# A fixed-address SBUF view laid over the existing buffers, with an early ScalarE write through it

A Trainium2 kernel in raw Bass, reviewed for correctness before it was run.

## The reference

~~~python
import math
import jax, jax.numpy as jnp
from jax import lax
import numpy as np
D_MODEL = 1024
BATCH = 1
SEQ = 512
DEPTH = 1
GRID_W = 64
CTX_LEN = 256
RET_HEADS = 4
RET_DK = D_MODEL // RET_HEADS
RET_DV = 2 * D_MODEL // RET_HEADS
RET_CHUNK = 128
DIFF_DH = 64
DIFF_HEADS = D_MODEL // (2 * DIFF_DH)
DIFF_DV = 2 * DIFF_DH
Q_BLOCK = 128
N_EXPERTS = 32
TOP_K = 4
D_FF = D_MODEL
SWIGLU_LIMIT = 7.0
SWIGLU_ALPHA = 1.702
MOE_BLOCK = 128
ROPE_BASE = 10000.0
EPS = 1e-6
RET_QK_W = RET_HEADS * RET_DK
RET_V_W = RET_HEADS * RET_DV
DIFF_QK_W = DIFF_HEADS * 2 * DIFF_DH
DIFF_V_W = DIFF_HEADS * DIFF_DV
IN_SPLITS = (RET_QK_W, RET_QK_W, RET_V_W, RET_V_W, DIFF_QK_W, DIFF_QK_W, DIFF_V_W, D_MODEL, D_MODEL)
IN_COLS = sum(IN_SPLITS)
kernel_name = "hybrid_retention_diffattn_moe_dit_block"
def _rmsnorm(x, g):
    xf = x.astype(jnp.float32)
    y = xf * lax.rsqrt(jnp.mean(xf * xf, axis=-1, keepdims=True) + EPS)
    return (y * g.astype(jnp.float32)).astype(x.dtype)
def _modulate(h, shift, scale):
    return h * (1.0 + scale) + shift
def _rope_axis(x, pos):
    half = x.shape[-1] // 2
    inv = ROPE_BASE ** (-jnp.arange(half, dtype=jnp.float32) / half)
    ang = pos.astype(jnp.float32)[:, None] * inv[None, :]
    cos, sin = jnp.cos(ang), jnp.sin(ang)
    x1 = x[..., :half].astype(jnp.float32)
    x2 = x[..., half:].astype(jnp.float32)
    return jnp.concatenate([x1 * cos - x2 * sin, x1 * sin + x2 * cos], axis=-1).astype(x.dtype)
def _rope_2d(x, row, col):
    d2 = x.shape[-1] // 2
    return jnp.concatenate([_rope_axis(x[..., :d2], row), _rope_axis(x[..., d2:], col)], axis=-1)
def _project(h, w_in):
    p = h @ w_in
    return jnp.split(p, np.cumsum(IN_SPLITS)[:-1].tolist(), axis=-1)
def _ret_heads(t, d):
    b, l, _ = t.shape
    return t.reshape(b, l, RET_HEADS, d).transpose(0, 2, 1, 3).astype(jnp.float32)
def _retention_scan(q, k, v, log_gamma, s0):
    b, h, l, _ = q.shape
    dv = v.shape[-1]
    n = l // RET_CHUNK
    def chunks(t):
        return t.reshape(b, h, n, RET_CHUNK, t.shape[-1]).transpose(2, 0, 1, 3, 4)
    j = jnp.arange(RET_CHUNK, dtype=jnp.float32)
    diff = j[:, None] - j[None, :]
    lg = log_gamma.astype(jnp.float32)
    decay_in = jnp.where(diff >= 0, jnp.exp(lg[:, None, None] * jnp.maximum(diff, 0.0)), 0.0)
    q_decay = jnp.exp(lg[:, None] * (j + 1.0))[:, :, None]
    k_decay = jnp.exp(lg[:, None] * (RET_CHUNK - 1.0 - j))[:, :, None]
    chunk_decay = jnp.exp(lg * RET_CHUNK)[:, None, None]
    def step(s, qkv):
        qc, kc, vc = qkv
        inner = jnp.einsum('bhid,bhjd->bhij', qc, kc) * decay_in
        o = jnp.einsum('bhij,bhjv->bhiv', inner, vc) + jnp.einsum('bhid,bhdv->bhiv', qc * q_decay, s)
        s = chunk_decay * s + jnp.einsum('bhjd,bhjv->bhdv', kc * k_decay, vc)
        return s, o
    s_fin, o = lax.scan(step, s0, (chunks(q), chunks(k), chunks(v)))
    return o.transpose(1, 2, 0, 3, 4).reshape(b, h, l, dv), s_fin
def _retention_bidir(q, k, v, log_g_fwd, log_g_bwd, s0_fwd, s0_bwd):
    o_f, s_f = _retention_scan(q, k, v, log_g_fwd, s0_fwd)
    flip = lambda t: t[:, :, ::-1]
    o_b, s_b = _retention_scan(flip(q), flip(k), flip(v), log_g_bwd, s0_bwd)
    return o_f + flip(o_b), s_f, s_b
def _diff_qk(t, g, row, col):
    b, l, _ = t.shape
    t = _rmsnorm(t.reshape(b, l, DIFF_HEADS, 2, DIFF_DH), g).transpose(0, 2, 3, 1, 4)
    if row is not None:
        t = _rope_2d(t, row, col)
    return t[:, :, 0], t[:, :, 1]
def _diff_attend(q1, q2, k1, k2, v, lam):
    scale = DIFF_DH ** -0.5
    s1 = jnp.einsum('bhqd,bhkd->bhqk', q1, k1).astype(jnp.float32) * scale
    s2 = jnp.einsum('bhqd,bhkd->bhqk', q2, k2).astype(jnp.float32) * scale
    a = jax.nn.softmax(s1, axis=-1) - lam * jax.nn.softmax(s2, axis=-1)
    return jnp.einsum('bhqk,bhkv->bhqv', a.astype(v.dtype), v)
def _diff_attend_blocks(q1, q2, k1, k2, v, lam):
    b, h, l, dh = q1.shape
    nb = l // Q_BLOCK
    blk = lambda t: t.reshape(b, h, nb, Q_BLOCK, dh).transpose(2, 0, 1, 3, 4)
    o = lax.map(lambda qq: _diff_attend(qq[0], qq[1], k1, k2, v, lam), (blk(q1), blk(q2)))
    return o.transpose(1, 2, 0, 3, 4).reshape(b, h, l, v.shape[-1])
def _moe(h, router_w, router_b, w1, b1, w2, b2):
    b, l, d = h.shape
    xt = h.reshape(-1, d)
    t = xt.shape[0]
    logits = (xt @ router_w + router_b).astype(jnp.float32)
    top_val, top_idx = lax.top_k(logits, TOP_K)
    gate = jax.nn.softmax(top_val, axis=-1)
    p = t * TOP_K
    expert_flat = top_idx.reshape(-1)
    order = jnp.argsort(expert_flat)
    sorted_e = expert_flat[order]
    counts = jnp.bincount(expert_flat, length=N_EXPERTS)
    padded = (counts + MOE_BLOCK - 1) // MOE_BLOCK * MOE_BLOCK
    pad_end = jnp.cumsum(padded)
    pad_start = pad_end - padded
    cnt_start = jnp.cumsum(counts) - counts
    dest = pad_start[sorted_e] + jnp.arange(p, dtype=jnp.int32) - cnt_start[sorted_e]
    n_blocks = -(-p // MOE_BLOCK) + N_EXPERTS
    rows = n_blocks * MOE_BLOCK
    row_tok = jnp.full((rows,), t, dtype=jnp.int32).at[dest].set((order // TOP_K).astype(jnp.int32))
    row_gate = jnp.zeros((rows,), jnp.float32).at[dest].set(gate.reshape(-1)[order])
    block_e = jnp.minimum(jnp.searchsorted(pad_end, jnp.arange(n_blocks) * MOE_BLOCK, side='right'),
                          N_EXPERTS - 1)
    x_pad = jnp.concatenate([xt, jnp.zeros((1, d), xt.dtype)], axis=0)
    xb = x_pad[row_tok].reshape(n_blocks, MOE_BLOCK, d)
    def expert_block(args):
        xblk, e = args
        hh = xblk @ w1[e] + b1[e]
        glu = jnp.minimum(hh[:, :D_FF], SWIGLU_LIMIT)
        lin = jnp.clip(hh[:, D_FF:], -SWIGLU_LIMIT, SWIGLU_LIMIT)
        act = glu * jax.nn.sigmoid(SWIGLU_ALPHA * glu) * (lin + 1.0)
        return act @ w2[e] + b2[e]
    yb = lax.map(expert_block, (xb, block_e)).reshape(rows, d)
    y = jax.ops.segment_sum(yb * row_gate[:, None].astype(yb.dtype), row_tok, num_segments=t + 1)[:t]
    return y.reshape(b, l, d)
def _layer(x, ctx, c, c_ctx, row, col, layer_idx, need_ctx_out,
           norm1_g, norm2_g, w_mod, b_mod, w_in, ret_decay_logit, ret_norm_g,
           diff_q_norm_g, diff_k_norm_g, diff_lambda, diff_norm_g,
           w_br_ret, w_br_diff, w_out, router_w, router_b, exp_w1, exp_b1, exp_w2, exp_b2):
    b, l, d = x.shape
    mod_l = (jax.nn.silu(c) @ w_mod + b_mod)[:, None, :]
    mod_c = (jax.nn.silu(c_ctx) @ w_mod + b_mod)[None, None, :]
    sh_a, sc_a, g_a, sh_f, sc_f, g_f = jnp.split(mod_l, 6, axis=-1)
    csh_a, csc_a, cg_a, csh_f, csc_f, cg_f = jnp.split(mod_c, 6, axis=-1)
    hl = _modulate(_rmsnorm(x, norm1_g), sh_a, sc_a)
    hc = _modulate(_rmsnorm(ctx, norm1_g), csh_a, csc_a)
    rq, rk, rv, rg, dq, dk, dv, ga, gb = _project(hl, w_in)
    crq, crk, crv, crg, cdq, cdk, cdv, cga, cgb = _project(hc, w_in)
    log_g = jax.nn.log_sigmoid(ret_decay_logit.astype(jnp.float32))
    qs = RET_DK ** -0.5
    lq = _rope_2d(_ret_heads(rq, RET_DK) * qs, row, col)
    lk = _rope_2d(_ret_heads(rk, RET_DK), row, col)
    lv = _ret_heads(rv, RET_DV)
    cq = _ret_heads(crq, RET_DK) * qs
    ck = _ret_heads(crk, RET_DK)
    cv = _ret_heads(crv, RET_DV)
    s0 = jnp.zeros((b, RET_HEADS, RET_DK, RET_DV), jnp.float32)
    ret_c, s_f, s_b = _retention_bidir(cq, ck, cv, log_g[0], log_g[1], s0, s0)
    ret_l, _, _ = _retention_bidir(lq, lk, lv, log_g[0], log_g[1], s_f, s_b)
    def ret_branch(o, gate):
        y = _rmsnorm(o, ret_norm_g[:, None, :])
        y = y.transpose(0, 2, 1, 3).reshape(o.shape[0], o.shape[2], RET_V_W).astype(gate.dtype)
        return (y * jax.nn.silu(gate)) @ w_br_ret
    lambda_init = 0.8 - 0.6 * math.exp(-0.3 * layer_idx)
    lp = diff_lambda.astype(jnp.float32)
    lam = jnp.exp(jnp.sum(lp[0] * lp[1])) - jnp.exp(jnp.sum(lp[2] * lp[3])) + lambda_init
    lq1, lq2 = _diff_qk(dq, diff_q_norm_g, row, col)
    lk1, lk2 = _diff_qk(dk, diff_k_norm_g, row, col)
    cq1, cq2 = _diff_qk(cdq, diff_q_norm_g, None, None)
    ck1, ck2 = _diff_qk(cdk, diff_k_norm_g, None, None)
    lvd = dv.reshape(b, l, DIFF_HEADS, DIFF_DV).transpose(0, 2, 1, 3)
    cvd = cdv.reshape(b, ctx.shape[1], DIFF_HEADS, DIFF_DV).transpose(0, 2, 1, 3)
    k1_all = jnp.concatenate([ck1, lk1], axis=2)
    k2_all = jnp.concatenate([ck2, lk2], axis=2)
    v_all = jnp.concatenate([cvd, lvd], axis=2)
    diff_l = _diff_attend_blocks(lq1, lq2, k1_all, k2_all, v_all, lam)
    def diff_branch(o):
        y = _rmsnorm(o, diff_norm_g) * (1.0 - lambda_init)
        y = y.transpose(0, 2, 1, 3).reshape(o.shape[0], o.shape[2], DIFF_V_W)
        return y @ w_br_diff
    def merge(yr, yd, gate_r, gate_d):
        return (jax.nn.sigmoid(gate_r) * yr + jax.nn.sigmoid(gate_d) * yd) @ w_out
    x_new = x + g_a * merge(ret_branch(ret_l, rg), diff_branch(diff_l), ga, gb)
    x_new = x_new + g_f * _moe(_modulate(_rmsnorm(x_new, norm2_g), sh_f, sc_f),
                               router_w, router_b, exp_w1, exp_b1, exp_w2, exp_b2)
    if need_ctx_out:
        diff_c = _diff_attend(cq1, cq2, ck1, ck2, cvd, lam)
        ctx = ctx + cg_a * merge(ret_branch(ret_c, crg), diff_branch(diff_c), cga, cgb)
        ctx = ctx + cg_f * _moe(_modulate(_rmsnorm(ctx, norm2_g), csh_f, csc_f),
                                router_w, router_b, exp_w1, exp_b1, exp_w2, exp_b2)
    return x_new, ctx
def setup_inputs(seed: int = 0) -> dict:
    key = jax.random.key(seed)
    ks = jax.random.split(key, 32)
    f32 = jnp.float32
    nrm = lambda k, shape, s: jax.random.normal(k, shape, f32) * s
    decay_base = jnp.asarray(np.log(2.0 ** (5 + np.arange(RET_HEADS)) - 1.0), f32)
    return {
        "x": nrm(ks[0], (BATCH, SEQ, D_MODEL), 1.0),
        "c": nrm(ks[1], (BATCH, D_MODEL), 1.0),
        "ctx": nrm(ks[2], (BATCH, CTX_LEN, D_MODEL), 1.0),
        "c_ctx": nrm(ks[3], (D_MODEL,), 1.0),
        "norm1_g": 1.0 + nrm(ks[4], (DEPTH, D_MODEL), 0.1),
        "norm2_g": 1.0 + nrm(ks[5], (DEPTH, D_MODEL), 0.1),
        "w_mod": nrm(ks[6], (DEPTH, D_MODEL, 6 * D_MODEL), 0.5 * D_MODEL ** -0.5),
        "b_mod": nrm(ks[7], (DEPTH, 6 * D_MODEL), 0.02),
        "w_in": nrm(ks[8], (DEPTH, D_MODEL, IN_COLS), D_MODEL ** -0.5),
        "ret_decay_logit": decay_base[None, None, :] + nrm(ks[9], (DEPTH, 2, RET_HEADS), 0.1),
        "ret_norm_g": 1.0 + nrm(ks[10], (DEPTH, RET_HEADS, RET_DV), 0.1),
        "diff_q_norm_g": 1.0 + nrm(ks[11], (DEPTH, DIFF_DH), 0.1),
        "diff_k_norm_g": 1.0 + nrm(ks[12], (DEPTH, DIFF_DH), 0.1),
        "diff_lambda": nrm(ks[13], (DEPTH, 4, DIFF_DH), 0.1),
        "diff_norm_g": 1.0 + nrm(ks[14], (DEPTH, DIFF_DV), 0.1),
        "w_br_ret": nrm(ks[15], (DEPTH, RET_V_W, D_MODEL), RET_V_W ** -0.5),
        "w_br_diff": nrm(ks[16], (DEPTH, DIFF_V_W, D_MODEL), DIFF_V_W ** -0.5),
        "w_out": nrm(ks[17], (DEPTH, D_MODEL, D_MODEL), D_MODEL ** -0.5),
        "router_w": nrm(ks[18], (DEPTH, D_MODEL, N_EXPERTS), D_MODEL ** -0.5),
        "router_b": nrm(ks[19], (DEPTH, N_EXPERTS), 0.01),
        "exp_w1": nrm(ks[20], (DEPTH, N_EXPERTS, D_MODEL, 2 * D_FF), D_MODEL ** -0.5),
        "exp_b1": nrm(ks[21], (DEPTH, N_EXPERTS, 2 * D_FF), 0.02),
        "exp_w2": nrm(ks[22], (DEPTH, N_EXPERTS, D_FF, D_MODEL), D_FF ** -0.5),
        "exp_b2": nrm(ks[23], (DEPTH, N_EXPERTS, D_MODEL), 0.02),
    }
def reference(x, c, ctx, c_ctx, norm1_g, norm2_g, w_mod, b_mod, w_in, ret_decay_logit, ret_norm_g,
              diff_q_norm_g, diff_k_norm_g, diff_lambda, diff_norm_g, w_br_ret, w_br_diff, w_out,
              router_w, router_b, exp_w1, exp_b1, exp_w2, exp_b2):
    n_tok = x.shape[1]
    ROWS = n_tok // GRID_W
    row = jnp.repeat(jnp.arange(ROWS, dtype=jnp.int32), GRID_W)
    col = jnp.tile(jnp.arange(GRID_W, dtype=jnp.int32), ROWS)
    for i in range(DEPTH):
        x, ctx = _layer(x, ctx, c, c_ctx, row, col, i, i < DEPTH - 1,
                        norm1_g[i], norm2_g[i], w_mod[i], b_mod[i], w_in[i], ret_decay_logit[i], ret_norm_g[i],
                        diff_q_norm_g[i], diff_k_norm_g[i], diff_lambda[i], diff_norm_g[i],
                        w_br_ret[i], w_br_diff[i], w_out[i], router_w[i], router_b[i],
                        exp_w1[i], exp_b1[i], exp_w2[i], exp_b2[i])
    return x
_drawn_inputs = setup_inputs
def setup_inputs(seed=0):
    import zlib
    import numpy as np
    out = dict(_drawn_inputs(seed))
    spreads = {}
    factors = {'ret_norm_g': 3.147,
     'diff_q_norm_g': 5.822,
     'diff_k_norm_g': 6.012,
     'diff_lambda': 8.0,
     'diff_norm_g': 2.776,
     'router_b': 4.099,
     'exp_b1': 8.0,
     'exp_b2': 8.0}
    for name, (base, spread) in spreads.items():
        noise = np.random.default_rng([zlib.crc32(name.encode()), seed]).standard_normal(out[name].shape)
        drawn = base * np.exp(spread * noise) if base else spread * noise
        out[name] = __import__('jax').numpy.asarray(drawn.astype(out[name].dtype))
    for name, factor in factors.items():
        out[name] = (out[name] * factor).astype(out[name].dtype)
    return out
~~~

## The kernel before

This version passed the check below.

Parts that the change does not touch are left out, as marked.

~~~python
import math
from contextlib import ExitStack
import concourse.bass as bass
from concourse import mybir
F32 = mybir.dt.float32
F32R = mybir.dt.float32r
BF16 = mybir.dt.bfloat16
I32 = mybir.dt.int32
U32 = mybir.dt.uint32
ALU = mybir.AluOpType
ACT = mybir.ActivationFunctionType
AX = mybir.AxisListType
P = 128
D = 1024
KC = D // P
L = 512
LT = L // P
C = 256
CT = C // P
T = L + C
TT = T // P
COL = 512
KH = 4
NRAW = 2
RSLOTS = 4
NSPL = 2
ERAW = 6
ESPL = 4
AHEAD = 3
RET_HEADS = 4
DK = D // RET_HEADS
DV = 2 * D // RET_HEADS
GRID_W = 64
GRID_H = L // GRID_W
DH = 64
HG = 4
GROUPS = 2
N_EXPERTS = 32
TOP_K = 4
LIMIT = 7.0
ALPHA = 1.702
GLU_TOP = ALPHA * LIMIT / (1.0 + math.exp(-ALPHA * LIMIT))
EPS = 1e-6
LAMBDA_INIT = 0.2
MAX_BLOCKS = L * TOP_K // P - 1 + N_EXPERTS
OVER = MAX_BLOCKS - N_EXPERTS
ITEMS = MAX_BLOCKS + 2
RQ, RK, RV, RG, DQ, DKK, DVV, GA, GB = 0, 1024, 2048, 4096, 6144, 7168, 8192, 9216, 10240
MOD_N = 8
MOD_SLOTS = 4
MOD_COLS = (0, 2, 1, 3)
RET0 = 0
RET = (RET0, 0, 0)
HEAD_N = 8
PIECES = 4
DIFF0 = RET0 + HEAD_N * RET_HEADS
DIFF = (DIFF0, 0, 0)
Q_AT, GA_AT, K_AT, GB_AT = (-2, 10), 2, (6, 14), 18
V_AT, FILL_AT, BR_AT, NEXT_AT = ((K_AT[0] + d, K_AT[1] + d) for d in (2, 4, 6, 8))
OUT0 = DIFF0 + 24
def head_at(h):
    return 2 + HEAD_N * h
MOE0, MOE_N = OUT0 + 4, 12
FIRST = 8
C_ID = 0
C_TRI = C_ID + P
C_WIN = C_TRI + P
WIN = 2 * L - P
C_ROPE_R = C_WIN + WIN
C_ROPE_D = C_ROPE_R + 2 * GRID_H + 2 * GRID_W
C_IOTA = C_ROPE_D + LT * 2 * DH
C_TOK = C_IOTA + N_EXPERTS
C_THR = C_TOK + LT
C_CODE = C_THR + 1
C_EXP = C_CODE + 1
C_EYE3 = C_EXP + 1
N_CONST = C_EYE3 + N_EXPERTS
A_WORDS = 17920
A_XT, A_X, A_SQ, A_MOD, A_BMOD = 0, 6144, 12288, 13824, 15872
A_RAWQK = 0
A_QT, A_KT, A_V, A_GATE, A_DEC, A_TMP = 3072, 4096, 5632, 8704, 10752, 12288
A_ACC = A_WORDS - 4096
A_PROB = 0
A_AT = 3072
A_OY, A_DV, A_DQT, A_DKT = 4608, 5632, 8704, 10752
A_ACC2 = 0
A_XN = 4096
A_GFB, A_GAB, A_A2B, A_SH2B = 8192, 9216, 10240, 11264
A_H2T = 0
A_HT = 12288
A_BSRC = 2048
A_GAP = 13312
A_RT = 15872
A_EW = 10240
A_PICK, A_SLOTS = 14336, 15360
A_XG, A_Y, A_GS, A_TH, A_AC = 0, 1024, 2048, 3072, 9216
MOD_A = 2 * D // COL
V_BANKS = (5, 6, 7, 0, 1, 2)
G_BANKS = (3, 4, 5, 6)
QK_BANKS = (1, 2, 3, 4)
def extra_k_bank(h):
    return 1 if h else 0
def branch_bank(c):
    return (5 + c) % 8
Q_BANKS = ((1, 2, 3, 4), (5, 6, 0, 7))
K_BANKS = ((5, 6, 7, 0, 1, 2), (5, 6, 7, 0, 1, 2))
TURN_BANKS = ((3, 4), (3, 4))
GA_BANKS = (5, 6, 7, 0, 1, 2, 3, 4)
GB_BANKS = (5, 6, 0, 7, 4, 5, 6, 7)
V_SEQ = ((3, 4, 5, 0, 1, 2), (3, 4, 5, 0, 1, 2))
DONE_HEADS = 8 * RET_HEADS
DONE_Q, DONE_K, DONE_V = ((DONE_HEADS + a, DONE_HEADS + b) for a, b in ((0, 13), (3, 16), (8, 21)))
DONE_OUT = DONE_HEADS + 26
OUT_PART = ((0, 1), (0, 0), (1, 0), (1, 1))
OUT_RAW = (2, 0, 1, 3)
def diff_bank(g, f):
    return (5 + f) % 8 if g == 0 else (1 + f) % 8
TURN0 = 6 * COL
HEAD0 = TURN0 + T
TURN_CUTS = ((COL, T), (0, COL))
def at(i, per, k):
    return i * per + k
def chunk(i, j):
    return j if isinstance(i, int) and i == 0 else i * MOE_N - (MOE_N - FIRST) + j
def rounds(i, j):
    first = (j if isinstance(i, int) and i == 0 else j - (MOE_N - FIRST)) % ERAW
    before = (first < MOD_SLOTS) + (first + MOD_SLOTS < MOD_N) + (first in OUT_RAW[::3])
    if isinstance(i, int) and i == 0:
        return before + j // ERAW
    return i * (MOE_N // ERAW) + before + (j - (MOE_N - FIRST)) // ERAW
def act_bank(i, hf):
    return 6 + hf if isinstance(i, int) and i == 0 else hf
def raw_slot(i, j):
    return j % ERAW if isinstance(i, int) and i == 0 else (j - (MOE_N - FIRST)) % ERAW
class Steps:
    def __init__(self, eng, sem, base=0):
        self.eng, self.sem, self.base, self.k = eng, sem, base, 0
    def did(self, ins):
        ins.then_inc(self.sem, 1)
        self.k += 1
    def wait(self):
        self.eng.wait_ge(self.sem, self.base + self.k)
def extra_blocks(eng, n_items, item):
    some = N_EXPERTS + 3
    with eng.Fori(N_EXPERTS, some) as i:
        with eng.If(i < n_items):
            item(i)
    with eng.If(some < n_items):
        with eng.Fori(some, MAX_BLOCKS) as i:
            with eng.If(i < n_items):
                item(i)
def build(nc, a, scratch):
    mod_d, h2_d, list_d, acc_d, accr_d = scratch
    ctx = ExitStack()
    with ctx:
        def sb(name, shape, dt=F32):
            return ctx.enter_context(nc.sbuf_tensor(name, shape, dt))
        def sem(name):
            return ctx.enter_context(nc.semaphore(name))
        cst = sb("cst", [P, N_CONST])
        raw = sb("raw", [P, RSLOTS, KH, COL])
        whi = sb("whi", [P, NSPL, KH, COL], F32R)
        wlo = sb("wlo", [P, NSPL, KH, COL], F32R)
        hhi = sb("hhi", [P, KC, T], F32R)
        hlo = sb("hlo", [P, KC, T], F32R)
        yhi = sb("yhi", [P, KH, L], F32R)
        ylo = sb("ylo", [P, KH, L], F32R)
        ar = sb("ar", [P, A_WORDS])
        ct = sb("ct", [P, 2, KC])
        mcols = sb("mcols", [P, 5, KC])
        ones = sb("ones", [P, 16])
        ss = sb("ss", [P, 16])
        sm = sb("sm", [P, 16])
        rs = sb("rs", [P, 16])
        rs2 = sb("rs2", [P, 8])
        half = sb("half", [P, 16])
        hsc = sb("hsc", [P, RET_HEADS, 8])
        hs = sb("hs", [P, 8])
        gqk = sb("gqk", [P, 2, DH])
        dng = sb("dng", [P, 1])
        lam = sb("lam", [P, 8])
        low_rows = sb("low_rows", [P, 1])
        nmx = sb("nmx", [P, 2, 2])
        den = sb("den", [P, 2, 2])
        rd = sb("rd", [P, 2, HG, 2])
        ratio = sb("ratio", [P, 2, 1])
        small = sb("small", [P, 32])
        def F(off, *shape):
            n = 1
            for s in shape:
                n *= s
            v = ar[:, off:off + n]
            if len(shape) == 1:
                return v
            names = "abc"[:len(shape)]
            return v.rearrange("p (%s) -> p %s" % (" ".join(names), " ".join(names)),
                               **{names[k]: shape[k] for k in range(len(shape) - 1)})
        ps = ctx.enter_context(nc.psum_tensor("ps", [P, 8, 512], F32))
        psf = ps[:, :, :].rearrange("p b n -> p (b n)")
        ident = cst[:, C_ID:C_ID + P]
        s_const = sem("s_const")
        s_cvec = sem("s_cvec")
        s_small = sem("s_small")
        s_x = [sem(f"s_x{k}") for k in range(3)]
        raw_loaded = [sem(f"raw_loaded{k}") for k in range(NRAW)]
        mod_stored = sem("mod_stored")
        mod_turned = sem("mod_turned")
        s_init = sem("s_init")
        s_norm = sem("s_norm")
        hi_made = sem("hi_made")
        lo_made = sem("lo_made")
        w_used = sem("w_used")
        mod_used = sem("mod_used")
        e_loaded = [sem(f"e_loaded{k}") for k in range(ERAW)]
        e_hi = sem("e_hi")
        e_lo = sem("e_lo")
        e_used = sem("e_used")
        dve_pre = sem("dve_pre")
        pool_pre = sem("pool_pre")
        c_turned = sem("c_turned")
        c_tanh = sem("c_tanh")
        c_silu = sem("c_silu")
        mod_rows = sem("mod_rows")
        x_sq = sem("x_sq")
        x_rstd = sem("x_rstd")
        x_normed = sem("x_normed")
        x_turned = sem("x_turned")
        x_kept = sem("x_kept")
        h_hi = sem("h_hi")
        h_lo = sem("h_lo")
        mod_vec = sem("mod_vec")
        piece_loaded = sem("piece_loaded")
        piece_step = sem("piece_step")
        piece_bias = sem("piece_bias")
        piece_sum = sem("piece_sum")
        piece_row = sem("piece_row")
        r_head = sem("r_head")
        r_exp = sem("r_exp")
        r_arg = sem("r_arg")
        r_step = sem("r_step")
        qk_out = sem("qk_out")
        rope_done = sem("rope_done")
        v_out = sem("v_out")
        g_tanh = sem("g_tanh")
        g_out = sem("g_out")
        sc_done = sem("sc_done")
        pt_done = sem("pt_done")
        o_done = sem("o_done")
        o_sq = sem("o_sq")
        o_rstd = sem("o_rstd")
        pool_r = sem("pool_r")
        y_done = sem("y_done")
        yt_done = sem("yt_done")
        yt_hi = sem("yt_hi")
        yt_lo = sem("yt_lo")
        br_done = sem("br_done")
        br_out = sem("br_out")
        gg_tanh = sem("gg_tanh")
        gate_done = sem("gate_done")
        gg_out = sem("gg_out")
        accr_stored = sem("accr_stored")
        accr_back = sem("accr_back")
        q_raw = sem("q_raw")
        q_sq = sem("q_sq")
        q_sum = sem("q_sum")
        q_rstd = sem("q_rstd")
        q_ready = sem("q_ready")
        q_turned = sem("q_turned")
        q_out = sem("q_out")
        dv_out = sem("dv_out")
        d_step = sem("d_step")
        pool_d = sem("pool_d")
        s_middle = sem("s_middle")
        s_done = sem("s_done")
        mx_done = sem("mx_done")
        p_done = sem("p_done")
        a_done = sem("a_done")
        at_turned = sem("at_turned")
        at_out = sem("at_out")
        ov_done = sem("ov_done")
        ob_out = sem("ob_out")
        ob_sum = sem("ob_sum")
        ob_rstd = sem("ob_rstd")
        yd_done = sem("yd_done")
        yd_turned = sem("yd_turned")
        yd_hi = sem("yd_hi")
        yd_lo = sem("yd_lo")
        bd_done = sem("bd_done")
        bd_out = sem("bd_out")
        m_sum = sem("m_sum")
        m_hi = sem("m_hi")
        m_lo = sem("m_lo")
        tile_done = sem("tile_done")
        vec2 = sem("vec2")
        rw_loaded = sem("rw_loaded")
        xn_done = sem("xn_done")
        tail = sem("tail")
        n2_sq = sem("n2_sq")
# ... lines 299 to 581 left out
        def _(pool):
# ... lines 583 to 587 left out
            pool.dma_start(mcols[:, 4, :], a["norm1_g"].rearrange("o (k p) -> p (o k)", p=P),
                           allow_slow_non_contiguous=True).then_inc(s_norm, 16)
            pool.memset(half[:, :], -0.5)
            pool.memset(ones[:, :], 1.0)
            st.did(pool.memset(small[:, :], 0.0))
# ... lines 593 to 611 left out
            def rstd(src, n, mean, st, out=None, m0=0):
# ... lines 613 to 615 left out
                return pool.tensor_tensor(out=rs[:, 0:n] if out is None else out, in0=sm[:, m0:m0 + n],
                                          in1=half[:, 0:n], op=ALU.pow)
            for k in range(3):
                pool.wait_ge(x_sq, 2 * k + 2)
                rstd(ss[:, 2 * k:2 * k + 2], 2, D, st, out=rs[:, 2 * k:2 * k + 2], m0=2 * k).then_inc(x_rstd, 1)
            more_inputs()
            pool.wait_ge(mod_vec, 2)
            pool.wait_ge(h_lo, KC)
            st.did(pool.memset(F(A_ACC, 4096), 0.0))
            st.wait()
            pool.dma_start(h2_d[L:L + P, :], F(A_ACC, D)).then_inc(s_init, 16)
            with pool.Fori(0, RET_HEADS) as h:
                pool.wait_ge(o_sq, at(h, LT, LT))
                rstd(ss[:, 0:LT], LT, DV, Steps(pool, pool_r, h)).then_inc(o_rstd, 1)
            PD = LT + TT + LT
            with pool.Fori(0, GROUPS) as g:
                for t in range(LT + TT):
                    sq = F(A_AT, 3, 512)[:, 2, :]
                    r = F(A_PROB, TT, 512)[:, t % TT, :]
                    pool.wait_ge(q_raw, at(g, LT + TT, t + 1))
                    hold()
                    pool.tensor_tensor(out=sq, in0=r, in1=r, op=ALU.mult).then_inc(q_sq, 1)
                    pool.wait_ge(q_sum, at(g, LT + TT, t + 1))
                    rstd(ss[:, 0:8], 8, DH, Steps(pool, pool_d, at(g, PD, t)), out=rs[:, 0:8] if t % 2 else rs2[:, 0:8]).then_inc(q_rstd, 1)
                for t in range(LT):
                    pool.wait_ge(ob_sum, at(g, LT, t + 1))
                    rstd(ss[:, 8:12], HG, 2 * DH, Steps(pool, pool_d, at(g, PD, LT + TT + t)),
                         out=rs[:, 8:12]).then_inc(ob_rstd, 1)
            pool.wait_ge(mod_stored, 16 * PIECES)
            for n, v in enumerate((mod_d[0:1, 4 * D:5 * D], mod_d[0:1, 3 * D:4 * D], a["norm2_g"])):
                pool.dma_start(mcols[:, n, :], v.rearrange("o (k p) -> p (o k)", p=P),
                               allow_slow_non_contiguous=True).then_inc(s_const, 16)
            pool.wait_ge(m_lo, KC)
            pool.memset(allone, 1.0).then_inc(ones_made, 1)
            pool.iota(slots_i, [[1, P]], base=1, channel_multiplier=0).then_inc(ones_made, 1)
            pool.memset(low_rows[:, :], 0.0).then_inc(ones_made, 1)
            for n, r in enumerate((32, 96)):
                pool.wait_ge(ones_made, 3 + n)
                pool.memset(low_rows[r:r + 32, :], -1.0).then_inc(ones_made, 1)
            pool.wait_ge(ones_made, 5)
            def row_rstd(t):
                pool.wait_ge(n2_sq, t + 1)
                rstd(ss[:, t:t + 1], 1, D, Steps(pool, pool_t, t), out=rs[:, t:t + 1], m0=t).then_inc(n2_rstd, 1)
            eye3 = cst[:, C_EYE3:C_EYE3 + N_EXPERTS]
            def list_tile(t):
                pool.wait_ge(route_ready, t + 1)
                for n in range(t * TOP_K, (t + 1) * TOP_K):
                    pool.indirect_dma_start(list_d, bass.IndirectOffsetOnAxis(ap=lrow[:, n:n + 1], axis=0),
                                            lval[:, n, :], None).then_inc(listed, 16)
            def gather(rows):
                pool.indirect_dma_start(F(A_XG, D), None, h2_d,
                                        bass.IndirectOffsetOnAxis(ap=rows, axis=0),
                                        bounds_check=L - 1, oob_is_err=False).then_inc(gathered, 16)
            firsti = first[:, :, :].bitcast(I32)
            for t in range(LT - 1):
                row_rstd(t)
            list_tile(0)
            row_rstd(LT - 1)
            pool.tensor_copy(sel, eye3[:, 0:1].broadcast_to((P, P))).then_inc(sel_ready, 1)
            list_tile(1)
            pool.wait_ge(first_ready, 1)
            pool.wait_ge(h2_stored, 16 * LT)
            gather(firsti[:, 0, 0:1])
            list_tile(2)
            list_tile(3)
            pool.tensor_copy(cur[:, :], firsti[:, 0, :]).then_inc(cur_ready, 1)
            pool.wait_ge(xt_turned, 2)
            pool.wait_ge(gathered, 16)
            gather(firsti[:, 1, 0:1])
            pool.wait_ge(listed, 16 * LT * TOP_K)
            pool.dma_start(listsb[:, :, :].rearrange("p (b e) w -> p b (e w)", b=4),
                           list_d.rearrange("(b p e) w -> p b (e w)", p=P, e=N_EXPERTS)).then_inc(list_back, 16)
            pool.wait_ge(items_ready, 1)
            pool.wait_ge(list_back, 16)
            n_items = pool.value_load(count_i[0:1, 0:1], min_val=N_EXPERTS, max_val=MAX_BLOCKS)
            def next_sel(i, e1):
                pool.wait_ge(sel_used, i + 1)
                hold()
                pool.tensor_copy(sel, cst[:, bass.ds(e1 + C_EYE3, 1)].broadcast_to((P, P))).then_inc(sel_ready, 1)
            def next_gather(i, code2):
                pool.wait_ge(xt_turned, i * 2 + 4)
                pool.wait_ge(gathered, i * 16 + 32)
                hold()
                pool.tensor_copy(nxt[:, :], listsb[:, bass.ds(code2, 1), :].rearrange(
                    "p o w -> p (o w)")).then_inc(pool_m, 1)
                pool.wait_ge(pool_m, i + 1)
                hold()
                gather(nxt[:, 0:1])
            def scatter(i):
                pool.wait_ge(y_out, i + 1)
                hold()
                pool.indirect_dma_start(a["out"], bass.IndirectOffsetOnAxis(ap=cur[:, 0:1], axis=0),
                                        F(A_Y, D), None, bounds_check=L - 1, oob_is_err=False,
                                        compute_op=ALU.add).then_inc(y_added, 16)
                pool.wait_ge(y_added, i * 16)
                hold()
            def item(i):
                code = pool.value_load(items_i[0:1, bass.ds(i, 1)], min_val=0, max_val=4 * N_EXPERTS - 1)
                e1 = pool.value_load(items_i[0:1, bass.ds(i + ITEMS + 1, 1)], min_val=0, max_val=N_EXPERTS - 1)
                code2 = pool.value_load(items_i[0:1, bass.ds(i + 2, 1)], min_val=0, max_val=4 * N_EXPERTS - 1)
                next_sel(i, e1)
                next_gather(i, code2)
                scatter(i)
                pool.tensor_copy(cur[:, :], listsb[:, bass.ds(code, 1), :].rearrange(
                    "p o w -> p (o w)")).then_inc(cur_ready, 1)
            next_sel(0, 1)
            pool.wait_ge(stored, 16 * LT)
            for t in range(LT):
                pool.wait_ge(gb_out, 2 * t + 2)
                hold()
                pool.indirect_dma_start(a["out"], bass.IndirectOffsetOnAxis(ap=lval[:, t * TOP_K, 0:1], axis=0),
                                        bias_rows[t], None, bounds_check=L - 1, oob_is_err=False,
                                        compute_op=ALU.add).then_inc(acc_init, 16)
            next_gather(0, 2)
            pool.wait_ge(acc_init, 16 * LT)
            with pool.Fori(1, N_EXPERTS) as i:
                item(i)
            extra_blocks(pool, n_items, item)
            pool.wait_ge(gathered, n_items * 16 + 32)
            hold()
            pool.wait_ge(y_out, n_items + 1)
            hold()
            pool.indirect_dma_start(a["out"], bass.IndirectOffsetOnAxis(ap=cur[:, 0:1], axis=0),
                                    F(A_Y, D), None, bounds_check=L - 1, oob_is_err=False,
                                    compute_op=ALU.add).then_inc(last_added, 16)
        @block.scalar
        def _(act):
            def hi(base, per, i, j):
                s = j % NRAW
                if not (isinstance(i, int) and per * i + base + j - RET0 < NSPL):
                    act.wait_ge(w_used, at(i, per, base - RET0 + j - NSPL + 1))
                act.wait_ge(raw_loaded[s], at(i, 16 * per // NRAW, 16 * (base // NRAW + j // NRAW + 1)))
                act.activation(whi[:, j % NSPL, :, :], raw[:, s, :, :], ACT.Copy).then_inc(hi_made, 1)
            act.wait_ge(c_turned, 1)
            act.activation(ct[:, :, :].rearrange("p a k -> p (a k)"), ps[:, 7, 0:2 * KC], ACT.Tanh,
                           scale=0.5).then_inc(c_tanh, 1)
            def x_squares(t):
                if t % 2 == 0:
                    act.wait_ge(s_x[t // 2], 32)
                if t:
                    act.wait_ge(x_sq, t)
                act.activation(F(A_SQ, D), F(A_X, TT, D)[:, t, :], ACT.Square,
                               accum_out=ss[:, t:t + 1]).then_inc(x_sq, 1)
            def x_keep(t):
                for q in range(2):
                    act.wait_ge(x_turned, 2 * t + q + 1)
                    act.activation(F(A_XT, KC, T)[:, 4 * q:4 * q + 4, t * P:(t + 1) * P],
                                   ps[:, 4 + 2 * (t % 2) + q, :].rearrange("p (c n) -> p c n", c=4),
                                   ACT.Copy).then_inc(x_kept, 1)
            act.wait_ge(r_arg, 1)
            act.activation(lgt[:, 1, :], lgt[:, 0, :], ACT.Exp).then_inc(r_exp, 1)
            act.activation(lam[:, 2:4], lam[:, 0:2], ACT.Exp).then_inc(r_exp, 1)
            for t in range(4):
                x_squares(t)
            x_keep(0)
            x_squares(4)
            x_keep(1)
            x_squares(5)
            for t in range(2, TT):
                x_keep(t)
            act.wait_ge(x_kept, 2 * TT)
            def h_high(k):
                xt = F(A_XT, KC, T)[:, k, :]
                act.activation(hhi[:, k, 0:L], xt[:, 0:L], ACT.Identity,
                               bias=mcols[:, 0, k:k + 1], scale=mcols[:, 1, k:k + 1])
                act.activation(hhi[:, k, L:T], xt[:, L:T], ACT.Identity,
                               bias=mcols[:, 2, k:k + 1], scale=mcols[:, 3, k:k + 1]).then_inc(h_hi, 1)
            for half_k in range(2):
                act.wait_ge(mod_vec, half_k + 1)
                for k in range(KH):
                    h_high(KH * half_k + k)
                hi(*RET, half_k)
            def used(base, per, i, j):
                act.wait_ge(w_used, at(i, per, base - RET0 + j + 1))
            NQ, NU = LT + TT, LT * HG
            rawt = F(A_PROB, TT, 512)
            def tile_end(j, done, n, tiles):
                if n < tiles - 1:
                    act.wait_ge(tile_done, done + n + 1)
                else:
                    used(*DIFF, j + 1)
            rawqk = F(A_RAWQK, 4, L)
            def decay(h):
                act.wait_ge(r_head, at(h, 3, 3))
                act.activation(F(A_DEC, 1536)[:, 0:WIN], F(A_DEC, 1536)[:, 0:WIN], ACT.Exp).then_inc(r_exp, 1)
                act.activation(F(A_DEC, 1536)[:, WIN:WIN + 640], cst[:, C_WIN + 256:C_WIN + WIN], ACT.Exp,
                               scale=hs[:, 0:1], bias=hs[:, 2:3]).then_inc(r_exp, 1)
                act.activation(F(A_TMP, 1024)[:, 0:640], cst[:, C_WIN + 256:C_WIN + WIN], ACT.Exp,
                               scale=hs[:, 1:2], bias=hs[:, 3:4]).then_inc(r_exp, 1)
            def raw_out(f):
                act.activation(rawqk[:, f, :], ps[:, QK_BANKS[f], :], ACT.Copy,
                               scale=DK ** -0.5 if f < 2 else 1.0).then_inc(qk_out, 1)
            def k_out(h):
                raw_out(2)
                raw_out(3)
                act.activation(F(A_KT, 2, T)[:, :, L:T], ps[:, extra_k_bank(h), :].rearrange("p (c n) -> p c n", c=2),
                               ACT.Copy).then_inc(qk_out, 1)
            def tile_out(n, bank):
                act.activation(rawt[:, n % TT, :], ps[:, bank, :], ACT.Copy).then_inc(q_raw, 1)
            def q_tiles(g):
                for t in range(LT):
                    tile_end(Q_AT[g], DONE_Q[g], t, LT)
                    tile_out(t, Q_BANKS[g][t])
            def gate_tanh(n):
                if n in (2, 3, 4, 5, 6, 7, KC + 7):
                    act.wait_ge(gg_out, KC + 1 if n >= KC else n - 1)
                bank = GA_BANKS[n] if n < KC else GB_BANKS[n - KC]
                if n % 4 < 3:
                    act.wait_ge(gate_done, n // 4 * 3 + n % 4 + 1)
                else:
                    used(*DIFF, (GA_AT, GA_AT + 2, GB_AT, NEXT_AT[1])[n // 4] + 1)
                act.activation(gate_buf[n], ps[:, bank, :], ACT.Tanh, scale=0.5).then_inc(gg_tanh, 1)
            decay(0)
            used(*RET, 0)
            raw_out(0)
            raw_out(1)
            hi(*RET, 2)
            used(*RET, 1)
            k_out(0)
            for h in range(RET_HEADS):
                b = head_at(h) - DIFF0
                hi(*DIFF, b + 1)
                hi(*DIFF, b + 2)
                for t in range(TT):
                    tile_end(b, 8 * h, t, TT)
                    act.activation(F(A_V, TT, DV)[:, t, :], ps[:, V_BANKS[t], :], ACT.Copy).then_inc(v_out, 1)
                hi(*DIFF, b + 3)
                hi(*DIFF, b + 4)
                for t in range(LT):
                    tile_end(b + 2, 8 * h + 5, t, LT)
                    act.activation(F(A_GATE, LT, DV)[:, t, :], ps[:, G_BANKS[t], :], ACT.Tanh,
                                   scale=0.5).then_inc(g_tanh, 1)
                hi(*DIFF, b + 5)
                for t in range(LT):
                    act.wait_ge(o_done, at(h, LT, t + 1))
                    if t:
                        act.wait_ge(o_sq, at(h, LT, t))
                    act.activation(F(A_TMP, L), ps[:, (5 + t) % 8, :], ACT.Square,
                                   accum_out=ss[:, t:t + 1]).then_inc(o_sq, 1)
                act.wait_ge(piece_row, h + 1)
                act.dma_start(mod_d[0:1, h * D + 2 * D:h * D + 3 * D], piece_b[32:33, :]).then_inc(mod_stored, 16)
                if h < RET_HEADS - 1:
                    used(*DIFF, b + 4)
                    raw_out(0)
                    raw_out(1)
                act.wait_ge(yt_done, at(h, LT, LT))
                for c in range(4):
                    act.activation(yhi[:, c, :], ps[:, (5 + c) % 8, :], ACT.Identity,
                                   scale=hs[:, 4 + c:5 + c]).then_inc(yt_hi, 1)
                hi(*DIFF, b + 6)
                if h < RET_HEADS - 1:
                    used(*DIFF, b + 5)
                    k_out(h + 1)
                    hi(*DIFF, b + 7)
                    decay(h + 1)
                else:
                    q_tiles(0)
                    hi(*DIFF, b + 7)
                hi(*DIFF, b + 8)
            hi(*DIFF, 3)
            hi(*DIFF, 4)
            for c in range(4):
                gate_tanh(c)
            hi(*DIFF, 5)
# ... lines 880 to 885 left out
            def merged_high(c):
# ... lines 887 to 889 left out
                if c == KH:
                    act.wait_ge(w_used, OUT0 - RET0)
                act.activation(mhi[c], F(A_ACC, KC, L)[:, c, :], ACT.Copy, scale=0.5).then_inc(m_hi, 1)
            for g in range(GROUPS):
                b = K_AT[g]
                def turned_q(n):
# ... lines 896 to 898 left out
                    act.activation(dst, ps[:, TURN_BANKS[g][n % 2], :].rearrange("p (c n) -> p c n", c=HG),
                                   ACT.Copy).then_inc(q_out, 1)
                def softmax(u, s):
                    act.wait_ge(mx_done, at(g, NU, u + 1))
# ... lines 903 to 906 left out
                def turned_out(u):
                    for hf, (k0, k1) in enumerate(TURN_CUTS):
                        act.wait_ge(at_turned, at(g, 2 * NU, 2 * u + hf + 1))
                        act.activation(F(A_AT, 2, T)[:, u % 2, k0:k1], psf[:, TURN0 + k0:TURN0 + k1],
                                       ACT.Copy).then_inc(at_out, 1)
                def head_out(u):
                    qt, c = u // HG, u % HG
                    act.wait_ge(ov_done, at(g, NU, u + 1))
                    act.activation(F(A_DQT, HG, L)[:, c, qt * P:(qt + 1) * P],
                                   psf[:, HEAD0:HEAD0 + P], ACT.Copy,
                                   scale=rd[:, qt % 2, c, 0:1]).then_inc(ob_out, 1)
                def y_high(c):
# ... lines 919 to 930 left out
                for n, t in enumerate(V_SEQ[g]):
                    tile_end(b + 2, DONE_V[g], n, TT)
                    act.activation(F(A_DV, TT, 512)[:, t, :], ps[:, K_BANKS[g][t], :],
                                   ACT.Copy).then_inc(dv_out, 1)
                    if n < 3:
                        turned_q(LT + 3 + n)
# ... lines 937 to 967 left out
            def out_high(k):
# ... lines 969 to 974 left out
                else:
                    act.wait_ge(e_loaded[OUT_RAW[k]], 16 * (MOD_N // MOD_SLOTS + 1))
                act.activation(out_w[0][k], out_raw(k), ACT.Copy).then_inc(hi_made, 1)
            out_high(0)
            for c in range(KH):
# ... lines 980 to 997 left out
            def x_columns(t, q):
# ... lines 999 to 1002 left out
                act.activation(F(A_H2T, 2, KC, P)[:, t % 2, 4 * q:4 * q + 4, :],
                               ps[:, n, :].rearrange("p (c n) -> p c n", c=4), ACT.Copy).then_inc(h2_out, 1)
            def hi_e(i, j):
                if isinstance(i, int) and i == 0 and j < ESPL:
# ... lines 1007 to 1010 left out
                act.wait_ge(e_loaded[s], rounds(i, j) * 16 + 16)
                act.activation(e_whi[j % ESPL], e_raw[s], ACT.Copy).then_inc(e_hi, 1)
            xthi = yhi[:, 0:2, :].rearrange("p a (k n) -> p (a k) n", n=P)
            acthi = ylo[:, 0:2, :].rearrange("p a (k n) -> p (a k) n", n=P)
            def x_high(n):
                for q in range(2):
                    act.wait_ge(xt_turned, n * 2 + q + 1)
                    act.activation(xthi[:, 4 * q:4 * q + 4, :], ps[:, q, :].rearrange("p (c n) -> p c n", c=4),
                                   ACT.Copy).then_inc(xt_hi, 1)
            def glu(i):
                act.wait_ge(e_used, chunk(i, FIRST - 1) + 1)
                act.activation(F(A_GS, D), psf[:, 2 * COL:4 * COL], ACT.Silu, scale=ALPHA).then_inc(glu_done, 1)
            def act_high(i):
                for hf in range(2):
                    act.wait_ge(act_turned, i * 2 + hf + 1)
                    act.activation(acthi[:, 4 * hf:4 * hf + 4, :], ps[:, act_bank(i, hf), :].rearrange("p (c n) -> p c n", c=4),
                                   ACT.Copy, scale=1.0 / ALPHA).then_inc(act_hi, 1)
            def item(i):
                for j in range(AHEAD, ESPL):
# ... lines 1030 to 1062 left out
            for q in range(2):
                act.activation(bias[q], bsrc[:, q * COL:(q + 1) * COL], ACT.Copy).then_inc(bias_hi, 1)
            hi_e(0, 2)
            hi_e(0, 3)
            x_high(0)
            act.wait_ge(b2_scaled, 1)
            act.activation(b23[0:32, :], b2, ACT.Copy).then_inc(gb_hi, 1)
            act.activation(b23[64:96, :], b2, ACT.Copy).then_inc(gb_hi, 1)
            act.wait_ge(route_step, 5)
            act.activation(dense3[0:32, :], ps[0:N_EXPERTS, 7, :], ACT.Copy).then_inc(gb_hi, 1)
            act.activation(dense3[32:64, :], ps[0:N_EXPERTS, 7, :], ACT.Copy).then_inc(gb_hi, 1)
            def bias_out(t):
                if t == 2:
# ... lines 1076 to 1079 left out
                for c in range(2):
                    act.activation(bias_rows[t][:, c * COL:(c + 1) * COL], ps[:, 6 + c, :],
                                   ACT.Copy).then_inc(gb_out, 1)
            for j in range(ESPL, FIRST - 1):
                hi_e(0, j)
# ... lines 1085 to 1106 left out
        def _(dve):
            V = nc.vector
# ... lines 1109 to 1327 left out
            NQ, NU = LT + TT, LT * HG
# ... lines 1329 to 1765 left out
        def _(pe):
            def mm(out, lhsT, rhs, start, stop, skip=False):
                return pe.matmul(out, lhsT, rhs, start=start, stop=stop, skip_group_check=skip)
            def split_ready(base, per, i, j):
                pe.wait_ge(lo_made, at(i, per, base - RET0 + j + 1))
            def proj_tokens(base, per, i, j0, tiles, bank, ready=None, half=None, xh=None, xl=None,
                            tile_done=None, between=None, seq=None, then=None):
                xh = xh or [hhi[:, k, :] for k in range(KC)]
                xl = xl or [hlo[:, k, :] for k in range(KC)]
                for kh in range(2):
                    j = j0 + kh
                    split_ready(base, per, i, j)
                    if half:
                        half(kh)
                    seq = seq or list(range(tiles))
                    order = [(kq, t) for kq in range(KH) for t in range(tiles)]
# ... lines 1782 to 1968 left out
            NQ, NU = LT + TT, LT * HG
# ... lines 1970 to 2307 left out
_INS = {
# ... lines 2309 to 2316 left out
def constants(np):
# ... lines 2318 to 2321 left out
    c[:, C_WIN:C_WIN + WIN] = np.arange(WIN)[None, :] - (L - P) - p[:, None]
    def angles(half, pos):
        inv = np.float32(10000.0) ** (-np.arange(half, dtype=np.float32) / np.float32(half))
        return pos.astype(np.float32)[None, :] * inv.astype(np.float32)[:, None]
    sign = np.where(p < 64, 1.0, -1.0)[:, None]
# ... lines 2327 to 2348 left out
def kernel(**inputs):
# ... lines 2350 to 2354 left out
    for name, shape in _INS.items():
        arrays[f"in_{name}"] = np.ascontiguousarray(np.asarray(inputs[name]).reshape(shape))
        aps[name] = nc.dram_tensor(f"in_{name}", shape, F32, kind="ExternalInput").ap()
    arrays["in_consts"] = constants(np)
    aps["consts"] = nc.dram_tensor("in_consts", (P, N_CONST), F32, kind="ExternalInput").ap()
    aps["out"] = nc.dram_tensor("out_x", (L, D), F32, kind="ExternalOutput").ap()
    scratch = (
        nc.dram_tensor("mod_rows_d", (2, 6 * D), F32, kind="Internal").ap(),
        nc.dram_tensor("h2_d", (L + P, D), F32, kind="Internal").ap(),
        nc.dram_tensor("list_d", (L * N_EXPERTS, 2), I32, kind="Internal").ap(),
        nc.dram_tensor("acc_d", (L + P, D), F32, kind="Internal").ap(),
        nc.dram_tensor("accr_d", (P, 4096), F32, kind="Internal").ap(),
# ... lines 2367 to 2371 left out
~~~

## The change

The change adds `yfree`, a plain float32 tensor of `yhi`'s shape, placed at a chosen SBUF byte offset, so that memory idle early in the kernel can be reached without the float32r type. ScalarE then writes eight columns of its last plane, copied from the constant tile `half`, before its normal work begins. The rest of the kernel, its semaphore counts and its results stay as they were.

~~~diff
--- before.py
+++ after.py
@@ -164,8 +164,9 @@
         hhi = sb("hhi", [P, KC, T], F32R)
         hlo = sb("hlo", [P, KC, T], F32R)
         yhi = sb("yhi", [P, KH, L], F32R)
         ylo = sb("ylo", [P, KH, L], F32R)
+        yfree = nc.alloc_sbuf_tensor_at("yfree", [P, KH, L], F32, offset=138720)
         ar = sb("ar", [P, A_WORDS])
         ct = sb("ct", [P, 2, KC])
         mcols = sb("mcols", [P, 5, KC])
         ones = sb("ones", [P, 16])
@@ -745,8 +746,9 @@
                 if not (isinstance(i, int) and per * i + base + j - RET0 < NSPL):
                     act.wait_ge(w_used, at(i, per, base - RET0 + j - NSPL + 1))
                 act.wait_ge(raw_loaded[s], at(i, 16 * per // NRAW, 16 * (base // NRAW + j // NRAW + 1)))
                 act.activation(whi[:, j % NSPL, :, :], raw[:, s, :, :], ACT.Copy).then_inc(hi_made, 1)
+            act.activation(yfree[:, 3, 0:8], half[:, 0:8], ACT.Copy)
             act.wait_ge(c_turned, 1)
             act.activation(ct[:, :, :].rearrange("p a k -> p (a k)"), ps[:, 7, 0:2 * KC], ACT.Tanh,
                            scale=0.5).then_inc(c_tanh, 1)
             def x_squares(t):
~~~

## The check

The check is the build for the chip, then a run in the instruction-level simulator with its race detector on. The run must end, and the outputs must be finite and agree with the reference within bounds. The ways it can end:

A. it passes
B. a data race: two accesses to the same memory (SBUF, PSUM or DRAM) that nothing orders, a PSUM bank conflict among them
C. a semaphore race: a wait that different increments can meet, or an increment or clear that is not ordered with a wait and can change what the wait sees
D. deadlock or hang: instructions wait on each other for ever, whether the build finds the cycle, the simulator stops, or the run times out
E. NaN or inf turns up in an output or on the way
F. wrong values: finite, but they differ from the reference by more than the check allows
G. a read of memory that was never written or still holds another tile's data, or an access out of bounds
H. the build refuses the kernel: no space, an operand or instruction that the hardware rules do not allow, or a check of the builder such as low-precision accumulation
I. the chip stops the program with an error

## The review, before the run

The change has two parts: an allocation at a hard-coded address, and one ScalarE instruction with no wait before it and no increment after it.

**Where `yfree` lies.** Rows in bytes per partition: `cst` 1879 words = 7516 (7520 if rounded to 32), `raw` 32768, `whi` and `wlo` 16384 each, `hhi` and `hlo` 24576 each, `yhi` and `ylo` 8192 each, `ar` 71680. Counted from the first tensor, `yhi` starts at 122208 and `ar` at 138592.
- With 16 KiB plus 128 bytes reserved in front, offset 138720 is exactly `yhi`. The equal shape suggests this is meant.
- With only 128 bytes in front, it is the start of `ar`.
- The tensors up to `ar` already end at 210272 of the roughly 208 KiB usable. No free 8 KiB hole exists, so `yfree` must overlap something.
- A builder that refuses overlapping placements would stop here. A call that takes an explicit offset probably allows them.

**The write to `yfree[:, 3, 0:8]`.** It covers 32 bytes at 138720 + 6144.
- If this is `yhi[:, 3, 0:8]`, the first later writer visible is ScalarE itself: `act.activation(yhi[:, c, :], ... ACT.Identity` under `yt_hi`.
- If this is `ar`, it falls near word 1536, inside `A_XT`. ScalarE's `x_keep(0)` rewrites those words after `x_turned`.
- ScalarE completes in order and a later instruction increments `c_tanh`, so the missing `then_inc` on this write looks harmless. The file uses the same idiom for the first of the two `hhi` activations in `h_high`.
- Nothing visible reads the eight values before they are overwritten. Early uses in the omitted lines remain a small risk.

**The read of `half[:, 0:8]`. This deserves the least trust.**
- Its writer is GpSimd: `pool.memset(half[:, :], -0.5)`. That comes after at least one `pool.dma_start(mcols[:, 4, :], ...)` in GpSimd's own stream.
- The memset carries no increment. Its completion is published through the later `st.did(pool.memset(small[:, :], 0.0))`.
- The new activation is ScalarE's first instruction. Only `def hi` stands before it. `act.wait_ge(c_turned, 1)` comes after it and cannot cover it.
- GpSimd does not wait for ScalarE before the memset either, so neither order is enforced.
- In the visible code `half` was private to GpSimd. Its only reader was the `pool.tensor_tensor(... in1=half[:, 0:n], op=ALU.pow)` in `rstd`, so no cross-engine edge for it was needed before.
- As the Trainium skill's architecture overview says, each engine runs its own stream and only semaphores synchronise them. This is a true unordered read and write of the same 32 bytes on 128 partitions.

If ScalarE runs first, it reads never-written bytes (NaN) and GpSimd writes them afterwards. If GpSimd runs first, the value is -0.5 but still unordered. A happens-before race detector objects either way. A NaN or uninitialised-read check could speak first in the former case, which is the main uncertainty about the letter. The final numbers would probably survive, because the destination is overwritten before use.

**Checked and found safe.**
- Semaphore counts: the new instruction neither waits nor increments, so `hi_made`, `w_used`, `c_tanh`, `x_sq` and the rest keep their values.
- Deadlock: no new wait is added.
- Shapes and dtypes: [128, 8] float32 to [128, 8] float32, SBUF to SBUF, offset a multiple of 4, both starting at partition 0. `ACT.Copy` is already used throughout.
- PSUM: untouched.
- Bounds: 138720 + 8192 = 146912, within the partition.
- Numerics: no value in the output path changes.

Chances: A 9%, B 61%, C 1%, D 1%, E 6%, F 1%, G 13%, H 7%, I 1%.

Forecast: B

## The result

The version read memory that it had not written, or went out of bounds.

~~~text
RuntimeError: Attempt to read data for sbuf tensor half (id: 23) accessed memory that's uninitialized
~~~

## The repair

A later version passed the same check. Against the failing version:

~~~diff
--- before.py
+++ after.py
@@ -741,19 +741,20 @@
                                     compute_op=ALU.add).then_inc(last_added, 16)
         @block.scalar
         def _(act):
             def hi(base, per, i, j):
                 s = j % NRAW
                 if not (isinstance(i, int) and per * i + base + j - RET0 < NSPL):
                     act.wait_ge(w_used, at(i, per, base - RET0 + j - NSPL + 1))
                 act.wait_ge(raw_loaded[s], at(i, 16 * per // NRAW, 16 * (base // NRAW + j // NRAW + 1)))
                 act.activation(whi[:, j % NSPL, :, :], raw[:, s, :, :], ACT.Copy).then_inc(hi_made, 1)
-            act.activation(yfree[:, 3, 0:8], half[:, 0:8], ACT.Copy)
+            act.wait_ge(s_cvec, 48)
+            act.activation(yfree[:, 3, 0:8], cst[:, 0:8], ACT.Copy)
             act.wait_ge(c_turned, 1)
             act.activation(ct[:, :, :].rearrange("p a k -> p (a k)"), ps[:, 7, 0:2 * KC], ACT.Tanh,
                            scale=0.5).then_inc(c_tanh, 1)
             def x_squares(t):
                 if t % 2 == 0:
                     act.wait_ge(s_x[t // 2], 32)
                 if t:
                     act.wait_ge(x_sq, t)
                 act.activation(F(A_SQ, D), F(A_X, TT, D)[:, t, :], ACT.Square,
~~~

## Why

**The fault.** The added line `act.activation(yfree[:, 3, 0:8], half[:, 0:8], ACT.Copy)` is the first instruction of the `@block.scalar` body. Only `def hi` stands before it there, and a definition emits nothing. The first wait in the printed ScalarE stream, `act.wait_ge(c_turned, 1)`, comes after the read.

The only writer of `half` in the printed code is `pool.memset(half[:, :], -0.5)`, on GpSimd. In GpSimd's own stream it follows a few omitted lines and the `pool.dma_start(mcols[:, 4, :], a["norm1_g"]...` issue. The declaration `half = sb("half", [P, 16])` reserves the bytes and writes nothing.

**Order of events.** ScalarE and GpSimd run separate streams, and no semaphore links the memset to the new read.
- ScalarE reaches its read with nothing ahead of it.
- GpSimd still has at least a DMA issue to get through before its memset.
- The read therefore came first and found columns 0 to 7 of `half` never written.

The simulator stopped there: "Attempt to read data for sbuf tensor half (id: 23) accessed memory that's uninitialized". The message names the source `half`, not the destination `yfree`.

Before the change the line did not exist. The printed use of `half` is `in1=half[:, 0:n]` in `rstd`, on the same engine as the memset and after it. In the printed code ScalarE needed no edge from the memset until the new line read `half` there.

**The repair.** It changes two things in the same place.
- The source becomes `cst[:, 0:8]`. This removes the read of `half`, and with it the missing edge from GpSimd.
- `act.wait_ge(s_cvec, 48)` is placed in front. The value 48 is three DMA completions of 16. It holds ScalarE until loads counted on `s_cvec` have landed.

The loads that raise `s_cvec` are in omitted lines. That one of them brings in `cst` is inferred from the repaired version passing with the race detector on.

This cures the fault: the repaired version passes with the race detector on, so the new read is taken to be ordered behind its writer and not merely later by luck. The two lines were not run apart. Changing the source alone would leave a first instruction that reads `cst` with no wait. Adding the wait alone would order nothing on GpSimd's memset, unless an omitted line ties the two. Neither was run.

Another change would keep `half` as the source. It would have ScalarE wait on a separate semaphore whose increment is attached to that memset, so that it fires when the memset completes (not run).

The allocation of `yfree` at `offset=138720` has nothing to do with the failure. The repair keeps it unchanged and passes, so the builder accepts the placement. The write through it raises no complaint in the repaired order.

**Not settled.** Which buffer lies under `yfree` depends on the base of the allocator, which is not shown. The run stopped at the read, so it does not show whether the race detector would have reported the same pair of accesses.

## On a chip

The ordering fault is real on a chip too: the Trainium skill's architecture overview says engines run in parallel and are ordered only by semaphores, so ScalarE would copy either -0.5 or whatever bytes `half` held before. Damage to the output is unlikely as far as the code shows, because no printed line reads those eight columns through `yfree`, and the first printed uses of those words in either candidate buffer rewrite them. The omitted lines and the exact address leave that open, and nothing was run on a chip.

## The review in hindsight

The review found the cause exactly. It named the read of `half[:, 0:8]` as the place of least trust, gave the memset on GpSimd as its writer, and saw that `c_turned` comes too late to cover it. It then chose B instead of G.

The step that fell short is "A NaN or uninitialised-read check could speak first in the former case", which it left as an uncertainty. It listed two orders and weighed them without deciding which one the machine takes. Its own facts point one way. ScalarE has nothing printed ahead of the read, while the memset has at least a `dma_start` issue ahead of it on GpSimd. No earlier printed line writes `half`. The read comes first, the bytes are unwritten, and the read check stops the run at that instruction.

The checks of counts, deadlock, PSUM and bounds were sound. The 7% for a builder refusal of `yfree` did not come true, since the repaired version keeps that allocation and passes.

## What to carry to other kernels

When an instruction is added at the head of an engine's stream, find the writer of each operand, the engine it runs on, and the wait that precedes the new read. A small constant tile used so far only on the engine that fills it has had no need of a semaphore to other engines. When the edge is missing, compare how much work stands ahead of the read and ahead of the write, to predict how the fault will show and not to judge it safe: in the simulator a first-instruction read of a buffer with no earlier writer can show up as an uninitialised read, and that can stop the run before any race is reported.
